# A change to a kernel

A Trainium2 kernel in Tile. Each change is traced through the code before it is run; then its result is given, and at the end why.

## The inputs

From the reference program:

~~~python
D_MODEL = 1024
BATCH = 1
SEQ = 256
DEPTH = 2
GRID_W = 64
CTX_LEN = 256
EPS = 1e-6
ROPE_THETA = 10000.0
A_HEADS = 4
A_DH = 64
A_W = A_HEADS * 2 * A_DH
Q_BLOCK = 128
B_GROUPS = 4
B_GW = 128
B_W = B_GROUPS * B_GW
POOL_WINDOWS = (2, 4, 8, 16)
C_HEADS = 8
C_DH = 64
C_W = C_HEADS * C_DH
NA_ROWS = 8
NA_COLS = 16
D_GROUPS = 4
D_GW = 128
D_W = D_GROUPS * D_GW
CHUNK = 128
N_BRANCH = 4
FFN_HIDDEN = ((8 * D_MODEL // 3 + 255) // 256) * 256
OFF_AQ = 0
OFF_AK = OFF_AQ + A_W
OFF_AV = OFF_AK + A_W
OFF_B = OFF_AV + A_W
OFF_CQ = OFF_B + B_W
OFF_CK = OFF_CQ + C_W
OFF_CV = OFF_CK + C_W
OFF_DU = OFF_CV + C_W
OFF_DV = OFF_DU + D_W
OFF_G = OFF_DV + D_W
IN_COLS = OFF_G + N_BRANCH * D_MODEL
BRANCH_WIDTHS = (A_W, B_W, C_W, D_W)
MIX_W = A_W + B_W + C_W + D_W
kernel_name = 'hybrid_gated_branch_diffusion_block'
_drawn_inputs = setup_inputs
def setup_inputs(seed: int = 0) -> dict:
    key = jax.random.key(seed)
    ks = jax.random.split(key, 24)
    f32 = jnp.float32
    D = D_MODEL
    L = DEPTH
    def nrm(k, shape, scale):
        return jax.random.normal(k, shape, f32) * scale
    return {
        'x': nrm(ks[0], (BATCH, SEQ, D), 1.0),
        'c': nrm(ks[1], (BATCH, D), 1.0),
        'ctx': nrm(ks[2], (BATCH, CTX_LEN, D), 1.0),
        'c_ctx': nrm(ks[3], (D,), 1.0),
        'w_mod': nrm(ks[4], (L, D, 6 * D), 0.5 * D ** -0.5),
        'b_mod': nrm(ks[5], (L, 6 * D), 0.02),
        'norm1_g': 1.0 + nrm(ks[6], (L, D), 0.02),
        'w_in': nrm(ks[7], (L, D, IN_COLS), D ** -0.5),
        'a_qk_g': 1.0 + nrm(ks[8], (L, 2, A_DH), 0.02),
        'a_lambda': nrm(ks[9], (L, 4, A_DH), 0.1),
        'a_subln_g': 1.0 + nrm(ks[10], (L, 2 * A_DH), 0.02),
        'b_pool_w': nrm(ks[11], (L, B_GROUPS, B_GW, B_GW), B_GW ** -0.5),
        'b_pool_s': 1.0 + nrm(ks[12], (L, B_W), 0.1),
        'c_qk_g': 1.0 + nrm(ks[13], (L, 2, C_DH), 0.02),
        'c_rpb': nrm(ks[14], (L, C_HEADS, 2 * NA_ROWS - 1, 2 * NA_COLS - 1), 0.5),
        'd_vn_g': 1.0 + nrm(ks[15], (L, D_W), 0.02),
        'd_ws': nrm(ks[16], (L, D_GROUPS, CHUNK, CHUNK), CHUNK ** -0.5),
        'd_bs': 1.0 + nrm(ks[17], (L, D_GROUPS, CHUNK), 0.02),
        'w_branch': nrm(ks[18], (L, MIX_W, D), A_W ** -0.5),
        'w_out': nrm(ks[19], (L, D, D), D ** -0.5),
        'norm2_g': 1.0 + nrm(ks[20], (L, D), 0.02),
        'w_gu': nrm(ks[21], (L, D, 2 * FFN_HIDDEN), D ** -0.5),
        'w_down': nrm(ks[22], (L, FFN_HIDDEN, D), FFN_HIDDEN ** -0.5),
    }
def setup_inputs(seed=0):
    import zlib
    import numpy as np
    out = dict(_drawn_inputs(seed))
    spreads = {}
    factors = {'norm1_g': 5.513,
     'a_qk_g': 8.0,
     'a_lambda': 8.0,
     'a_subln_g': 64.0,
     'b_pool_s': 2.809,
     'c_qk_g': 8.0,
     'c_rpb': 8.0,
     'd_vn_g': 8.0,
     'd_bs': 8.0,
     'norm2_g': 7.14}
    for name, (base, spread) in spreads.items():
        noise = np.random.default_rng([zlib.crc32(name.encode()), seed]).standard_normal(out[name].shape)
        drawn = base * np.exp(spread * noise) if base else spread * noise
        out[name] = __import__('jax').numpy.asarray(drawn.astype(out[name].dtype))
    for name, factor in factors.items():
        out[name] = (out[name] * factor).astype(out[name].dtype)
    return out
~~~

## The kernel

This version passes the check below. Parts that the changes do not touch are left out, as marked.

~~~python
import math
from contextlib import ExitStack
from itertools import islice
import numpy as np
import concourse.bass as bass
import concourse.tile as tile
from concourse import mybir
from concourse._compat import with_exitstack
F32 = mybir.dt.float32
F32R = mybir.dt.float32r
I32 = mybir.dt.int32
BF16 = mybir.dt.bfloat16
# ... lines 13 to 17 left out
P = 128
D = 1024
KD = D // P
SEQ = 256
CTX = 256
DEPTH = 2
GRID_W = 64
EPS = 1e-6
HID = 2816
NHT = HID // P
POOL_WINDOWS = (2, 4, 8, 16)
COL_A, COL_B, COL_C, COL_DU, COL_DV, COL_G = 0, 1536, 2048, 3584, 4096, 4608
OFF_AQ, OFF_AK, OFF_AV, OFF_CQ, OFF_CK, OFF_CV, OFF_DV = range(0, 7 * 512, 512)
OFF_B, OFF_DU, OFF_G = 0, 512, 1024
MASKED = -1.0e30
N_SLOT = 13
@with_exitstack
def hybrid_block(ctx: ExitStack, tc: tile.TileContext, t: dict, out: bass.AP):
# ... lines 36 to 38 left out
    wraw = ctx.enter_context(tc.tile_pool(name="wraw", bufs=4))
    wsp = ctx.enter_context(tc.tile_pool(name="wsp", bufs=3))
    slot = ctx.enter_context(tc.tile_pool(name="slot", bufs=N_SLOT))
    tmp = ctx.enter_context(tc.tile_pool(name="tmp", bufs=4))
    atp = ctx.enter_context(tc.tile_pool(name="atp", bufs=6))
    ptp = ctx.enter_context(tc.tile_pool(name="ptp", bufs=4))
    stk = ctx.enter_context(tc.tile_pool(name="stk", bufs=1))
# ... lines 46 to 57 left out
    def quad(name, shape):
        return ptp.tile(shape, F32, tag="q", name=name)
# ... lines 60 to 62 left out
        return atp.tile([P, 512], F32, tag="at", name=name)
    def new_slot(name, dt=F32):
        return slot.tile([P, 4, 512], dt, tag="S", name=name)
# ... lines 66 to 68 left out
    def new_pair(name, n_tok):
        if n_tok > SEQ:
            return new_slot(name + "_hi", F32R), new_slot(name + "_lo", F32R)
        both = slot.tile([P, 2, 4, SEQ], F32R, tag="S", name=name)
# ... lines 73 to 75 left out
    def weave(main, *fillers):
        owed = [0.0] * len(fillers)
        for _ in main:
            for n, (f, rate) in enumerate(fillers):
                owed[n] += rate
                while owed[n] >= 1.0:
                    owed[n] -= 1.0
                    if next(f, 0) is None:
                        continue
                    owed[n] = -1.0e9
    def drain(f):
        for _ in f:
            pass
    deferred = []
    def defer(f, wait):
        deferred.append([wait, f])
# ... lines 92 to 102 left out
    def lo_of(o, full, hi):
        return nc.vector.tensor_tensor(o, full, hi.bitcast(F32), op=ALU.subtract)
# ... lines 105 to 132 left out
        h = smb.tile([P, 32], F32, tag="nh", name="nr_h")[:, :n]
# ... lines 134 to 137 left out
        for _ in range(3):
# ... lines 139 to 150 left out
                wf = wraw.tile([P, 1024], F32, tag="wraw", name="w_mod")
# ... lines 152 to 165 left out
    def first_load(part):
        ws = []
        for k0 in range(0, KD, 4):
            w = slot.tile([P, 2, 4, 256], F32, tag="S", name="w_mod0")
            for v in range(2):
                nc.sync.dma_start(w[:, v], t["w_mod"][k0 // 4, 4 * v + part])
            ws.append(w)
        return ws
    def first_conditioning(part, ws):
        ps = aux("ps_mod")
        for k in range(KD):
            for v in range(2):
                j = 64 * v + 32 * (k % 2)
                mm(ps[j:j + 32, :256], csil[:, k, :], ws[k // 4][:, v, k % 4, :], k < 2, k >= KD - 2)
# ... lines 180 to 185 left out
        k0 = 2 * part
        for s in range(2):
            nc.vector.tensor_tensor(mcol[0][:, 0:2, s, k0:k0 + 2], view[:, s], bcol[0][:, 0:2, k0:k0 + 2], op=ALU.add)
    def gate_row(l, vec, s):
        g = quad("gate_row", [P, 2, 512])
        r = mscr[l, vec // 3, s * D:(s + 1) * D].rearrange("(o h n) -> o h n", o=1, h=2)
        nc.sync.dma_start(g, r.to_broadcast([P, 2, 512]))
        return g
    def split_weights(src, into=None):
        _, nk, nc_ = src.shape
        raw = wraw.tile([P, 1024], F32, tag="wraw", name="w_raw")
        rv = raw[:, :nk * nc_].rearrange("p (k n) -> p k n", k=nk)
        nc.sync.dma_start(rv, src)
        if into is None:
            hi = wsp.tile([P, 1024], F32R, tag="whi", name="w_hi")
            lo = wsp.tile([P, 1024], F32R, tag="wlo", name="w_lo")
            hv = hi[:, :nk * nc_].rearrange("p (k n) -> p k n", k=nk)
            lv = lo[:, :nk * nc_].rearrange("p (k n) -> p k n", k=nk)
        else:
            hv, lv = into
# ... lines 206 to 217 stand in the diff
            k0, hv, lv = held[order[n]]
            for i in group:
                for k in range(2):
                    ah, al = act(k0 + k, i)
                    mm(banks[i], ah, hv[:, k, :], n == 0 and k == 0, False)
                    mm(banks[i], ah, lv[:, k, :], False, False)
                    mm(banks[i], al, hv[:, k, :], False, n == n_k // 2 - 1 and k == 1)
                if n == n_k // 2 - 1:
                    consume(i, banks[i])
        up = list(range(n_k // 2))
        late = up[-2:] if pairs else []
        for n in up:
            into = kept() if first is not None and given is None and n < n_k // 2 - 2 else None
            hv, lv = split_weights(w[n, col // 512], into) if given is None else given[n]
            held.append((2 * n, hv, lv))
            flush(len(groups[0]) // 2)
            if n not in late:
                products(n, groups[0], up)
            yield
        for i in groups[0] if late else []:
            for n in late:
                products(n, [i], up)
            yield
        for group in groups[1:]:
            for n in up:
                flush(len(group) // 2)
                products(n, group, up[::-1] if not ahead else up)
                yield
    def by_token_wide(w, col, act, n_k, tiles, consume):
        banks = {i: bank(f"pw{i}") for i in tiles}
        for n in range(n_k // 2):
            c0 = col // 256
            raw = wraw.tile([P, 1024], F32, tag="wraw", name="w_raw")
            nc.sync.dma_start(raw.rearrange("p (c k n) -> p c k n", c=2, k=2),
                              w[n // 2, c0:c0 + 2, :, n % 2 * 2:n % 2 * 2 + 2].rearrange("c p k n -> p c k n"))
            hi = wsp.tile([P, 1024], F32R, tag="whi", name="w_hi")
            lo = wsp.tile([P, 1024], F32R, tag="wlo", name="w_lo")
            nc.scalar.copy(hi, raw)
            lo_of(lo, raw, hi)
            hv, lv = (x.rearrange("p (c k n) -> p c k n", c=2, k=2) for x in (hi, lo))
# ... lines 258 to 269 left out
    def split_pair(w, cols, n, kept=False, later=False):
# ... lines 271 to 274 left out
    def split_pair_now(w, cols, n, kept, later):
        raw = wraw.tile([P, 1024], F32, tag="wraw", name="w_raw")
# ... lines 277 to 279 left out
        if kept:
            both = slot.tile([P, 2, 1024], F32R, tag="S", name="keep")
            hi, lo = both[:, 0], both[:, 1]
        else:
            hi = wsp.tile([P, 1024], F32R, tag="whi", name="w_hi")
            lo = wsp.tile([P, 1024], F32R, tag="wlo", name="w_lo")
# ... lines 286 to 291 left out
    def by_token_pair(w, cols, act, n_k, tiles, consume, first=None, given=()):
        groups = [tiles] if first is None else [first, [i for i in tiles if i not in first]]
        banks = {i: bank(f"pg{i}") for i in tiles}
        held = []
        def products(n, group, begin, end):
            hv, lv = held[n]
            for i in group:
                o = banks[i].rearrange("p (c n) -> p c n", c=2)
                for k in range(2):
                    ah, al = act(2 * n + k, i)
                    mm(o, ah, hv[:, :, k, :], begin and k == 0, False)
                    mm(o, ah, lv[:, :, k, :], False, False)
                    latest[0] = mm(o, al, hv[:, :, k, :], False, end and k == 1).ins
                if end:
                    consume(i, banks[i])
        up = list(range(n_k // 2))
        for n in up:
            if n < len(given):
                held.append(given[n])
            else:
                held.append(split_pair(w, cols, n))
            flush(1)
            products(n, groups[0], n == 0, n == up[-1])
            yield
        for group in groups[1:]:
            for n in up:
                flush(1)
                products(n, group, n == 0, n == up[-1])
                yield
    def by_feature(w, col, act, n_k, n_tok, consume):
        ps = [bank(f"pf{j}")[:, :n_tok] for j in range(2)]
        for k0 in range(0, n_k, 4):
            hv, lv = split_weights(w[k0 // 4, col // 256])
            flush(2 if n_tok > SEQ else 1)
            for j in range(2):
                feature_products(ps[j], hv, lv, act, k0, n_k, j, 0, n_tok)
# ... lines 328 to 330 left out
    def feature_products(o, hv, lv, act, k0, n_k, j, a, b, begin=None, end=None):
        c = slice(j * P, (j + 1) * P)
        begin = k0 == 0 if begin is None else begin
        end = k0 + 4 == n_k if end is None else end
        for k in range(4):
            ah, al = act(k0 + k)
# ... lines 337 to 352 stand in the diff
                    feature_products(banks[n][j], hv, lv, act, k0, 8, j, SEQ, n_tok)
                yield
        for n, k0, hv, lv in held[::-1]:
            flush(2 if n_tok > SEQ else 1)
            for j in range(2):
                feature_products(banks[n][j], hv, lv, act, k0, 8, j, 0, SEQ, k0 == 4, k0 == 0)
            if n == 0 and k0 == 0:
                for m, (_, _, consume) in enumerate(cols):
                    for j in range(2):
                        consume(j, banks[m][j])
            yield
    def modulated(l, g_name, v_shift, v_scale, res):
        gcol = small("gcol", KD)
        nc.sync.dma_start(gcol, t[g_name][l])
        hs, ls = [], []
        n, ms, a = {}, {}, {}
        def squares(s, i, hf):
            if hf == 0:
                ms[s, i] = asmall("ms", 2)
# ... lines 372 to 383 stand in the diff
                ls.extend(new_slot(f"h_lo{i}", F32R) for i in range(2))
            if s not in a:
                a[s] = asmall("mod_a", KD)
            ka, kb = ks[0], ks[-1] + 1
            nc.vector.scalar_tensor_tensor(a[s][:, ka:kb], mcol[l][:, v_scale, s, ka:kb], 1.0, gcol[:, ka:kb], op0=ALU.add, op1=ALU.mult)
            for k0 in ks[::2]:
                pt = aux("ps_nT")
                for u in range(2):
                    for i in range(2):
                        nc.tensor.transpose(pt[:, u * 256 + i * P:u * 256 + (i + 1) * P], n[s, i][:, (k0 + u) * P:(k0 + u + 1) * P], ident)
                full = work("h_full")
                for u in range(2):
                    nc.scalar.activation(full[:, u * 256:(u + 1) * 256], pt[:, u * 256:(u + 1) * 256], AF.Identity,
                                         bias=mcol[l][:, v_shift, s, k0 + u:k0 + u + 1], scale=a[s][:, k0 + u:k0 + u + 1])
                fv = full.rearrange("p (u n) -> p u n", u=2)
                hd = hs[k0 // 4][:, k0 % 4:k0 % 4 + 2, s * 256:(s + 1) * 256]
                ld = ls[k0 // 4][:, k0 % 4:k0 % 4 + 2, s * 256:(s + 1) * 256]
                nc.scalar.copy(hd, fv)
                lo_of(ld, fv, hd)
        def put_tile(s, i, ks):
# ... lines 404 to 406 left out
            if s not in a:
                a[s] = asmall("mod_a", KD)
                nc.vector.scalar_tensor_tensor(a[s], mcol[l][:, v_scale, s], 1.0, gcol, op0=ALU.add, op1=ALU.mult)
            pts = [aux("ps_nT")[:, :2 * P] for _ in range(2)]
            full = work("h_full")
            t0 = s * 256 + i * P
            hd = hs[ks[0] // 4][:, :, t0:t0 + P]
            part = lambda u: (full[:, u * P:(u + 1) * P], pts[u // 2][:, u % 2 * P:(u % 2 + 1) * P],
                              a[s][:, ks[u]:ks[u] + 1], mcol[l][:, v_shift, s, ks[u]:ks[u] + 1])
            def turn():
                for u in range(4):
                    nc.tensor.transpose(part(u)[1], n[s, i][:, ks[u] * P:(ks[u] + 1) * P], ident)
# ... lines 419 to 423 left out
                for u in range(2, 4):
                    o, x, scale, shift = part(u)
                    nc.vector.scalar_tensor_tensor(o, x, scale, shift.to_broadcast([P, P]), op0=ALU.mult, op1=ALU.add)
            fv = full.rearrange("p (u n) -> p u n", u=4)
# ... lines 428 to 433 stand in the diff
    def moving_of(hs, ls, n_tok):
        return lambda k: (hs[k // 4][:, k % 4, :n_tok], ls[k // 4][:, k % 4, :n_tok])
    def qk_consumer(name, qk, op, row, which=None, wait=2, groups=((0, 1, 2, 3),)):
        ready = {}
        def consume(i, ps):
            group = [g for g in groups if i in g][0]
            n = awork("qn")
            nc.scalar.copy(n, ps)
            sq = work("sq")
            nc.scalar.activation(sq, ps, AF.Square, scale=0.125)
            if group not in ready:
                ready[group] = smb.tile([P, 32], F32, tag="ms", name="hms"), smb.tile([P, 32], F32, tag="rs", name="hrs"), []
            ms, rs_all, scales = ready[group]
            j = 8 * group.index(i)
            nc.vector.tensor_reduce(ms[:, j:j + 8], sq.rearrange("p (g d) -> p g d", g=8), axis=AX.X, op=ALU.add)
            rs = rs_all[:, j:j + 8]
            def scale():
                n3 = n.rearrange("p (g d) -> p g d", g=8)
                nc.vector.tensor_tensor(n3, n3, rs.unsqueeze(2).to_broadcast([P, 8, 64]), op=ALU.mult)
                if which is not None and i < 2:
                    cg, sg = op["rope", which]
                    w = work("qw")
                    for b in range(2):
                        sgb = sg[:, i, :].rearrange("p (a b e) -> p a b e", a=2, b=2)[:, :, b, :]
                        w4 = w.rearrange("p (g a b e) -> p g a b e", g=8, a=2, b=2)[:, :, :, b, :]
                        n4 = n.rearrange("p (g a b e) -> p g a b e", g=8, a=2, b=2)[:, :, :, 1 - b, :]
                        nc.vector.tensor_tensor(w4, n4, sgb.unsqueeze(1).to_broadcast([P, 8, 2, 16]), op=ALU.mult)
                    nc.vector.tensor_tensor(n3, n3, cg[:, i:i + 1, :].to_broadcast([P, 8, 64]), op=ALU.mult)
                    nc.vector.tensor_tensor(n, n, w, op=ALU.add)
                defer(flip, wait)
            def flip():
                if name not in qk:
                    qk[name] = new_slot(name)
                pt = aux("ps_qT")
                for f in range(4):
                    nc.tensor.transpose(pt[:, f * P:(f + 1) * P], n[:, f * P:(f + 1) * P], ident)
                o = qk[name][:, :, i * P:(i + 1) * P]
                if which is not None and i < 2:
                    nc.scalar.copy(o, pt.rearrange("p (f n) -> p f n", f=4))
                else:
                    nc.scalar.activation(o, pt.rearrange("p (f n) -> p f n", f=4), AF.Copy, scale=op["gqc"][:, row:row + 1])
            scales.append(scale)
            if len(scales) == len(group):
                rsqrt_rows(rs_all[:, :8 * len(group)], ms[:, :8 * len(group)])
                for f in scales:
                    defer(f, wait)
        return consume
# ... lines 481 to 486 left out
    def stacked(qT, kT, hp, n_q):
        qs = stk.tile([P, 2, 512], F32R, tag="qs", name="q_stack")[:, :, :n_q]
        ks = stk.tile([P, 2, 512], F32R, tag="ks", name="k_stack")
# ... lines 490 to 498 left out
    def score(o, parts, c, qt, k0, n_key):
        qs, ks, ql = parts
# ... lines 501 to 503 left out
    def diff_attention(qT, kT, v, tiles, y_hi, y_lo, nlam, gsub):
        nt = len(tiles)
        st = {}
        def keys(qt):
            return (0, 4) if qt < 2 else (2, 2)
        def scores(h, qt):
            k0, nk = keys(qt)
# ... lines 511 to 530 left out
        def flip(h, qt):
            nk = keys(qt)[1]
# ... lines 533 to 539 left out
        def values(h, qt):
            k0, nk = keys(qt)
# ... lines 542 to 549 left out
        def finish(h):
# ... lines 551 to 555 left out
            rs = asmall("u_rs", nt)
# ... lines 557 to 561 left out
        def put(h):
            u = st.pop(("y", h))
            pt = aux("ps_yT")[:, :nt * P]
            for qt in range(nt):
                nc.tensor.transpose(pt[:, qt * P:(qt + 1) * P], u[:, qt * P:(qt + 1) * P], ident)
            hd = y_hi[:, h, :nt * P]
            nc.scalar.activation(hd, pt, AF.Copy, scale=gsub)
            nc.vector.scalar_tensor_tensor(y_lo[:, h, :nt * P], pt, gsub, hd.bitcast(F32), op0=ALU.mult, op1=ALU.subtract)
# ... lines 570 to 572 left out
        end = (nt - 1)
# ... lines 574 to 588 left out
    def head_attention(l, qT, kT, v, tiles, y_hi, y_lo):
        st = {}
        def keys(qt):
            return (0, 4) if qt < 2 else (2, 2)
        def scores(h, qt):
            hp = h // 2
            k0, nk = keys(qt)
# ... lines 596 to 610 left out
        def flip(h, qt):
            nk = keys(qt)[1]
# ... lines 613 to 619 left out
        def values(hp, s):
            k0, nk = keys(2 * s)
            pts = [st.pop(("pT", 2 * hp + c, s)) for c in range(2)]
            po = aux("ps_co")[:, :256]
            for k in range(nk):
                for c in range(2):
                    h = 2 * hp + c
                    mm(po[64 * c:64 * c + 64, :], v[:, k0 + k, h * 64:(h + 1) * 64], pts[c][:, k, :], k == 0, k == nk - 1)
            hd = y_hi[:, hp, s * 256:s * 256 + 256]
            nc.scalar.copy(hd, po)
            lo_of(y_lo[:, hp, s * 256:s * 256 + 256], po, hd)
        def stack(hp):
            b = quad("bias", [P, 2, 6, 64])
# ... lines 633 to 635 left out
            st["bias"] = b
            st["parts"] = stacked(qT, kT, hp, len(tiles) * P)
        units = []
        for hp in range(4):
            units.append(("stack", hp))
            for s in range(len(tiles) // 2):
# ... lines 642 to 653 left out
    def load_res(src, name):
        r = slot.tile([P, 2, D], F32, tag="S", name=name)
        nc.sync.dma_start(r, src.rearrange("(i p) d -> p i d", p=P))
        return r
    xscr = dscr.tile([SEQ, D], F32, name="xscr")
    later = []
    def cond_steps():
        while later:
            yield from conditioning(*later[0])
# ... lines 663 to 668 stand in the diff
    for l in range(DEPTH):
        last = l == DEPTH - 1
        lam_init = 0.8 - 0.6 * math.exp(-0.3 * l)
        n_tok = SEQ if last else SEQ + CTX
        tiles = [0, 1] if last else [0, 1, 2, 3]
        streams = [0] if last else [0, 1]
        w_in, w_inf = t["w_in"][l], t["w_inf"][l]
        op = {}
        def small_operands():
# ... lines 678 to 691 left out
            turn = quad("turn", [P, 2, 2, 2, 64])
# ... lines 693 to 697 left out
        if l == 0:
            res = [load_res(t["x"], "res_x"), load_res(t["ctx"], "res_c")]
# ... lines 700 to 702 left out
            hs, ls, squares, norm, put = modulated(l, "norm1_g", 0, 1, res)
            for s in range(2):
                for i in range(2):
                    squares(s, i, 0)
                    squares(s, i, 1)
                    norm(s, i)
            def quarters():
                loaded = [first_load(0), first_load(1)]
                for part in range(4):
                    if part in (1, 2):
                        loaded.append(first_load(part + 1))
                    first_conditioning(part, loaded[part])
                    for s in range(2):
                        put(s, range(2 * part, 2 * part + 2))
# ... lines 717 to 719 left out
                        small_operands()
                    yield
            begin = quarters()
            next(begin)
        else:
# ... lines 725 to 731 stand in the diff
        def merge_by_token(n, br, yh, yl):
            if n == 0:
                acc.append(slot.tile([P, 2, D], F32, tag="S", name="acc"))
            if n == 3:
                for i in range(2):
                    h, lo = new_pair(f"ac{i}", n_tok)
                    ac_hi.append(h)
                    ac_lo.append(lo)
            for half_ in range(2):
                cols = slice(half_ * 512, half_ * 512 + 512)
# ... lines 742 to 745 left out
                yield from by_token_wide(w_inf, OFF_G + br * D + half_ * 512, st, KD, tiles, gate)
                def merge(i, ps):
                    a = acc[0][:, i, cols]
# ... lines 749 to 753 left out
                yield from by_token_wide(t["w_branch"][l, br:br + 1], half_ * 512,
                                         lambda k, i: (yh[:, k, i * P:(i + 1) * P], yl[:, k, i * P:(i + 1) * P]), 4, tiles, merge)
# ... lines 756 to 768 left out
        def merge_branch(n, br, yh, yl):
            if last:
# ... lines 771 to 774 left out
            if n == 3:
                for i in range(2):
                    h, lo = new_pair(f"ac{i}", n_tok)
                    ac_hi.append(h)
                    ac_lo.append(lo)
            for d0 in range(0, KD, 2):
# ... lines 781 to 784 left out
                yield from by_feature(w_inf, OFF_G + br * D + d0 * P, mv, KD, n_tok, gate)
# ... lines 786 to 797 left out
                yield from by_feature(t["w_branch"][l, br:br + 1], d0 * P,
                                      lambda k: (yh[:, k, :n_tok], yl[:, k, :n_tok]), 4, n_tok, merge)
        qk = {}
        wait = 2
        def mixing():
# ... lines 803 to 806 left out
            lpr = work("lpr")[:, :128].rearrange("p (a d) -> p a d", a=2)
            av4 = al.rearrange("p (a b) d -> p a b d", a=2)
            nc.vector.tensor_tensor(lpr, av4[:, :, 0, :], av4[:, :, 1, :], op=ALU.mult)
            nc.vector.tensor_reduce(lp, lpr, axis=AX.X, op=ALU.add)
            nc.scalar.activation(lp, lp, AF.Exp)
# ... lines 812 to 818 stand in the diff
                if n:
                    mixing()
                yield from part
        weave(a_proj(), (begin, 1.0 if l == 0 else 1.3))
        ya_hi, ya_lo = new_pair("ya", n_tok)
        def a_attn():
            while deferred:
                yield
            yield from diff_attention(qk["aq"], qk["ak"], qk["av"], tiles, ya_hi, ya_lo, op["nlam"], op["gsub"])
        def d_branch():
            vD = new_slot("vD")
            mix = quad("mix", [P, 2, 4, P])
# ... lines 831 to 833 left out
            def dv_consumer(i, ps):
# ... lines 835 to 837 left out
                rs = small("drs", 1)
                rsqrt_eps(rs, ms)
                nc.vector.tensor_scalar_mul(vD[:, i, :], ps, rs)
            yield from by_token(w_in, OFF_DV, st, KD, tiles, dv_consumer)
            yd_hi, yd_lo = new_pair("yd", n_tok)
            for g0 in (0, 2):
                uD = quad("uD", [P, 2, 512])
                yield from by_feature(w_inf, OFF_DU + g0 * P, mv, KD, n_tok,
                                      lambda j, ps: nc.scalar.copy(uD[:, j, :n_tok], ps))
                for g in (g0, g0 + 1):
                    ps = aux("ps_sv")[:, :n_tok]
                    for i in tiles:
                        mm(ps[:, i * P:(i + 1) * P], vD[:, i, g * P:(g + 1) * P], wst[:, g, :], True, True)
                    y = work("yd")[:, :n_tok]
                    nt = len(tiles)
# ... lines 853 to 855 left out
                    nc.scalar.copy(yd_hi[:, g, :n_tok], y)
# ... lines 857 to 863 left out
        def c_proj():
            yield from by_token(w_in, OFF_CQ, st, KD, tiles, qk_consumer("cq", qk, op, 4, None, wait, (tuple(tiles),)))
            yield from by_token(w_in, OFF_CK, st, KD, [0, 1, 2, 3], qk_consumer("ck", qk, op, 5, None, wait))
            yield from by_token(w_in, OFF_CV, st, KD, [0, 1, 2, 3], keep_consumer("cv", qk))
        weave(c_proj(), (f, 0.6 if last else 1.5))
        drain(f)
# ... lines 870 to 875 left out
        def b_products():
            yb.extend(new_pair("yb", n_tok))
            held = slot.tile([P, 4, SEQ + P], F32, tag="S", name="pool_c")
# ... lines 879 to 884 left out
                    bufs = slot.tile([P, 3, 2, SEQ + 16], F32, tag="S", name="pool")
# ... lines 886 to 903 left out
            def project(pair):
                yb_hi, yb_lo = yb[:2]
                both = aux("ps_pw") if ns == 1 else None
                for g in pair:
                    ps = aux("ps_pw") if ns > 1 else both[:, g % 2 * SEQ:g % 2 * SEQ + SEQ]
# ... lines 909 to 911 left out
            for g0 in (2, 0):
                cs = [window(g0), window(g0 + 1)]
                yield from by_feature(w_inf, OFF_B + g0 * P, mv, KD, n_tok, lambda j, ps: cs[j](j, ps))
            yb.append(project)
        def b_merge():
            for n, pair in enumerate(((2, 3), (0, 1))):
                defer(lambda pair=pair: yb[2](pair), n + 1)
            yield from merge_branch(2, 1, yb[0], yb[1])
        f = c_attn()
        if last:
            weave(b_products(), (f, 0.9))
            weave(merge_branch(1, 0, ya_hi, ya_lo), (f, 0.9))
            weave(b_merge(), (f, 0.9))
        else:
            weave(merge_branch(1, 0, ya_hi, ya_lo), (f, 2.0))
            drain(f)
            weave(b_products(), (cond, 0.85))
            weave(b_merge(), (cond, 0.85))
        drain(f)
        weave(merge_branch(3, 2, yc_hi, yc_lo), (cond, 0.85))
# ... lines 932 to 956 stand in the diff
                def consume(i, ps):
                    s, ii = i // 2, i % 2
                    y = work("rs_y")
                    nc.vector.tensor_tensor(y, ps, rows[s][:, nh, :], op=ALU.mult)
                    rr = res[s][:, ii, nh * 512:(nh + 1) * 512]
                    nc.vector.tensor_tensor(rr, rr, y, op=ALU.add)
                    if not final:
                        return
                    if nxt is None:
                        nc.sync.dma_start(out[i * P:(i + 1) * P, nh * 512:(nh + 1) * 512], rr)
                    else:
                        nxt[2](s, ii, nh)
                return consume
# ... lines 970 to 979 stand in the diff
                first_pairs.append(both)
                for _ in range(4):
                    next(products)
                low()
                norm(0, 0)
                for _ in range(3):
                    next(products)
                a, b = (put.tile(0, 0, range(k0, k0 + 4)) for k0 in (0, 4))
                a[0](), b[0]()
                a[1](), a[2](), a[3](), b[1](), b[2](), b[3](), a[4]()
                next(products)
                b[4]()
                norm(0, 1)
                first_pairs.append(split_pair(t["w_gu"][l], (0, NHT // 2), 3))
                drain(products)
                for _ in range(3):
                    next(g)
                a, b = (put.tile(0, 1, range(k0, k0 + 4)) for k0 in (0, 4))
                a[0](), b[0]()
                a[1](), a[2](), a[3](), b[1](), b[2](), a[4]()
                behind.extend([b[3]().ins, b[4]().ins])
                for _ in range(5):
                    next(g)
        if l == 0:
# ... lines 1004 to 1022 stand in the diff
                hid = []
                def act_h(k, i):
                    x = hid[k // 4]
                    return x[:, k % 4, 0, i * P:(i + 1) * P], x[:, k % 4, 1, i * P:(i + 1) * P]
                for h0 in range(p0, p1, 2):
                    if (h0 - p0) % 4 == 0:
                        hid.append(slot.tile([P, 4, 2, n_tok], F32R, tag="S", name="hid"))
                    prods = {}
                    def gated(i, ps):
                        sl = work("silu")[:, :256]
                        nc.scalar.activation(sl, ps[:, :256], AF.Silu)
                        if not prods:
                            prods["both"] = awork("prod")
                        p_ = prods["both"][:, i * 256:i * 256 + 256]
                        nc.vector.tensor_tensor(p_, sl, ps[:, 256:], op=ALU.mult)
                    def turn(prods=prods, x=hid[-1], j=(h0 - p0) % 4):
                        pt = aux("ps_hT")
                        pr = prods["both"]
# ... lines 1041 to 1044 left out
                        hd = x[:, j:j + 2, 0, :]
                        nc.scalar.copy(hd, pv)
                        lo_of(x[:, j:j + 2, 1, :], pv, hd)
                    yield from by_token_pair(t["w_gu"][l], (h0 // 2, NHT // 2 + h0 // 2), st2, KD, tiles, gated,
                                             [0] if h0 == 0 else None, first_pairs if h0 == 0 else ())
# ... lines 1050 to 1056 stand in the diff
                def act_h(k, i):
                    x = hid[k // per]
                    return x[:, k % per, 0, i * P:(i + 1) * P], x[:, k % per, 1, i * P:(i + 1) * P]
                for h0 in range(p0, p1, 2):
                    sl = {}
                    if (h0 - p0) % per == 0:
                        hid.append(slot.tile([P, per, 2, n_tok], F32R, tag="S", name="hid"))
                    def act(j, ps):
                        sl[j] = work("silu")[:, :n_tok]
                        nc.scalar.activation(sl[j], ps, AF.Silu)
                    def prod(j, ps):
                        h = h0 - p0 + j
                        nc.vector.tensor_tensor(sl[j], sl[j], ps, op=ALU.mult)
                        hd = hid[h // per][:, h % per, 0, :]
                        nc.scalar.copy(hd, sl[j])
# ... lines 1072 to 1105 stand in the diff
    nf = 16
    inv = (f(10000.0) ** (-np.arange(nf, dtype=f) / f(nf))).astype(f)
    ar = (tok // GRID_W).astype(f)[:, None] * inv
    ac = (tok % GRID_W).astype(f)[:, None] * inv
    ang = np.concatenate([ar, ar, ac, ac], axis=-1).astype(f)
# ... lines 1111 to 1115 left out
    col = np.arange(GRID_W)
    w0 = np.clip(col - 8, 0, GRID_W - 16)
    ok = (col[None, :] >= w0[:, None]) & (col[None, :] < w0[:, None] + 16)
# ... lines 1119 to 1125 left out
def _laid_out(i):
    a = {k: np.asarray(v) for k, v in i.items()}
    f = np.float32
    col8 = lambda v: v.reshape(DEPTH, KD, P).transpose(0, 2, 1)
    col4 = lambda v: v.reshape(DEPTH, 4, P).transpose(0, 2, 1)
    cc = np.stack([a["c"][0], a["c_ctx"]], axis=-1).reshape(KD, P, 2).transpose(1, 0, 2)
    swap = lambda v: v.reshape(DEPTH, 2, 2, 16)[:, :, ::-1].reshape(DEPTH, 64)
    aqk, cqk = a["a_qk_g"], a["c_qk_g"]
    qk = np.stack([aqk[:, 0], swap(aqk[:, 0]), aqk[:, 1], swap(aqk[:, 1]), cqk[:, 0], cqk[:, 1]], axis=1)
    col = np.arange(GRID_W)
    dc = np.clip(col[None, :] - col[:, None] + 15, 0, 30)
# ... lines 1137 to 1139 left out
    def pieces(w, nk, nc_):
        m, k, n = w.shape
        return w.reshape(m, k // (nk * P), nk, P, n // nc_, nc_).transpose(0, 1, 4, 3, 2, 5)
    by_token = lambda w: pieces(w, 2, 512)
    by_feature = lambda w: pieces(w, 4, 256)
    w_in = a["w_in"]
# ... lines 1146 to 1170 left out
~~~

## The check

Each version is built for the chip and then run in the instruction-level simulator with its race detector on. The run must end, and the outputs must be finite and agree with the reference within bounds. A version can fail by a data race, a semaphore race, a deadlock, NaN or inf, wrong values, a read of memory that it has not written, or a refusal by the build. The simulator fills memory that was never written with NaN and refuses most reads of bytes that still belong to an earlier tile. Tile gives a tile its slot at its first write; tiles of one tag take their slots in the order in which the code first writes them, while other ready work may be reordered; a deadlock over slots is found when the kernel is built.

## Change 1, to the kernel above

~~~diff
--- before.py
+++ after.py
@@ -206,12 +206,21 @@
         nc.scalar.copy(hv, rv)
         lo_of(lv, rv, hv)
         return hv, lv
+    def split_steps(src, into=None):
+        _, nk, nc_ = src.shape
+        raw = wraw.tile([P, 1024], F32, tag="wraw", name="w_raw")
+        rv = raw.rearrange("p (k n) -> p k n", k=nk)
+        nc.sync.dma_start(rv, src)
+        if into is None:
+            into = wsp.tile([P, 1024], F32R, tag="whi", name="w_hi"), wsp.tile([P, 1024], F32R, tag="wlo", name="w_lo")
+        hv, lv = (x.rearrange("p (k n) -> p k n", k=nk) for x in into)
+        return (hv, lv), lambda: nc.scalar.copy(hv, rv), lambda: lo_of(lv, rv, hv)
     behind = []
     def kept():
         both = slot.tile([P, 2, 2, 512], F32R, tag="S", name="keep")
         return both[:, 0], both[:, 1]
     def by_token(w, col, act, n_k, tiles, consume, first=None, ahead=False, pairs=False, given=None):
-        groups = [tiles] if first is None else [first, [i for i in tiles if i not in first]]
+        groups = [tiles] if first is None else first if isinstance(first[0], list) else [first, [i for i in tiles if i not in first]]
         banks = {i: bank(f"pt{i}") for i in tiles}
         held = []
         def products(n, group, order):
@@ -337,16 +346,12 @@
             mm(o[:, a:b], hv[:, k, c], ah[:, a:b], begin and k == 0, False)
             mm(o[:, a:b], hv[:, k, c], al[:, a:b], False, False)
             mm(o[:, a:b], lv[:, k, c], ah[:, a:b], False, end and k == 3)
-    def by_feature_pair(cols, act, n_tok):
+    def by_feature_pair(cols, act, n_tok, given):
         banks = [[bank(f"pf{j}")[:, :n_tok] for j in range(2)] for _ in cols]
         held = []
         for n, (w, col, _) in enumerate(cols):
             for k0 in (0, 4):
-                into = None
-                if n == 0:
-                    kept = slot.tile([P, 2, 4, 256], F32R, tag="S", name="keep")
-                    into = kept[:, 0], kept[:, 1]
-                hv, lv = split_weights(w[k0 // 4, col // 256], into)
+                hv, lv = given[len(held)]
                 held.append((n, k0, hv, lv))
                 flush(2 if n_tok > SEQ else 1)
                 for j in range(2):
@@ -372,12 +377,16 @@
             c = slice(hf * 512, hf * 512 + 512)
             nc.scalar.activation(work("n_sq"), res[s][:, i, c], AF.Square, scale=1.0 / math.sqrt(D), accum_out=ms[s, i][:, hf:hf + 1])
         def norm(s, i):
+            norm_of(s, i)()
+        def norm_of(s, i):
             m = ms[s, i]
             rs = asmall("rs", 1)
             nc.vector.scalar_tensor_tensor(rs, m[:, 0:1], EPS, m[:, 1:2], op0=ALU.add, op1=ALU.add)
             nc.gpsimd.tensor_tensor(rs, rs, half[:, :1], op=ALU.pow)
-            n[s, i] = quad("n_tok", [P, D])
-            nc.vector.tensor_scalar_mul(n[s, i], res[s][:, i, :], rs)
+            def norm_apply():
+                n[s, i] = quad("n_tok", [P, D])
+                nc.vector.tensor_scalar_mul(n[s, i], res[s][:, i, :], rs)
+            return norm_apply
         def put(s, ks):
             if not hs:
                 hs.extend(new_slot(f"h_hi{i}", F32R) for i in range(2))
@@ -428,6 +437,7 @@
             return (turn, scalar_half, vector_half, lambda: nc.scalar.copy(hd, fv),
                     lambda: lo_of(ls[ks[0] // 4][:, :, t0:t0 + P], fv, hd))
         put.tile = put_tile
+        norm.of = norm_of
         return hs, ls, squares, norm, put
     def stationary_of(hs, ls):
         return lambda k, i: (hs[k // 4][:, k % 4, i * P:(i + 1) * P], ls[k // 4][:, k % 4, i * P:(i + 1) * P])
@@ -663,6 +673,7 @@
             done.add(later.pop(0))
     cond = cond_steps()
     done = set()
+    ak_done, ak_products = [], []
     def need(l, gi):
         while (l, gi) not in done:
             next(cond)
@@ -725,7 +736,7 @@
             small_operands()
             hs, ls = begin_next
             nc.sync.dma_start(xscr.rearrange("(i p) d -> p i d", p=P), res[0])
-            begin = put_x
+            begin = iter(())
         st = stationary_of(hs, ls)
         mv = moving_of(hs, ls, n_tok)
         acc, ac_hi, ac_lo = [], [], []
@@ -812,7 +823,12 @@
             nc.vector.tensor_tensor(nlam, lp[:, 1:2], lp[:, 0:1], op=ALU.subtract)
             nc.vector.tensor_scalar(nlam, nlam, 1.0, -lam_init, op0=ALU.mult, op1=ALU.add)
         def a_proj():
-            yield from by_token(w_in, OFF_AK, st, KD, [0, 1, 2, 3], qk_consumer("ak", qk, op, 2, 1, wait, ((2, 3), (0, 1)) if last else ((0, 1, 2, 3),)), None if l == 0 else [2, 3], True)
+            keys_done = qk_consumer("ak", qk, op, 2, 1, wait, ((2, 3), (0, 1)) if last else ((0, 1, 2, 3),))
+            if last:
+                ak_done.append(keys_done)
+                yield from ak_products[0]
+            else:
+                yield from by_token(w_in, OFF_AK, st, KD, [0, 1, 2, 3], keys_done)
             queries = by_token(w_in, OFF_AQ, st, KD, tiles, qk_consumer("aq", qk, op, 0, 0, wait, (tuple(tiles),)))
             values = by_token(w_in, OFF_AV, st, KD, [0, 1, 2, 3], keep_consumer("av", qk))
             for n, part in enumerate((values, queries) if last else (queries, values)):
@@ -932,25 +948,56 @@
         res = [load_res(t["x"] if l == 0 else xscr, "res_x")]
         if not last:
             res.append(load_res(t["ctx"], "res_c"))
-        def boundary(nxt):
-            _, _, squares, norm, put = nxt
-            def ctx_steps():
-                for _ in range(3):
-                    yield
-                for i in range(2):
-                    norm(1, i)
-                for k0 in range(0, KD, 2):
-                    yield
-                    put(1, range(k0, k0 + 2))
-                yield
-            def x_steps():
-                for i in range(2):
-                    norm(0, i)
-                yield
-                for k0 in range(0, KD, 2):
-                    put(0, range(k0, k0 + 2))
-                    yield
-            return ctx_steps(), x_steps()
+        def stream_by_stream(products, nxt, g, srcs, given):
+            norm, put = nxt[3].of, nxt[4].tile
+            ks = range(0, 4), range(4, 8)
+            def split(n):
+                both, hi, lo = split_steps(srcs[n], split_slot() if n == 0 else None)
+                given.append(both)
+                return hi, lo
+            def split_slot():
+                both = slot.tile([P, 2, 1024], F32R, tag="S", name="keep")
+                return both[:, 0], both[:, 1]
+            with tc.manual_schedule(engines={mybir.EngineType.PE, mybir.EngineType.DVE, mybir.EngineType.Activation}):
+                hi0, lo0 = split(0)
+                hi0()
+                for _ in range(4):
+                    next(products)
+                lo0()
+                hi1, lo1 = split(1)
+                hi1()
+                norm(1, 0)()
+                for _ in range(4):
+                    next(products)
+                lo1()
+                apply = norm(1, 1)
+                a, b = (put(1, 0, k) for k in ks)
+                a[0](), b[0]()
+                a[1](), a[2](), apply(), a[3](), a[4](), b[1](), b[2](), b[3](), b[4]()
+                for _ in range(4):
+                    next(products)
+                a, b = (put(1, 1, k) for k in ks)
+                a[0](), b[0]()
+                apply = norm(0, 0)
+                a[1](), a[2](), apply(), a[3](), a[4](), b[1](), b[2](), b[3]()
+                for _ in range(2):
+                    next(products)
+                hi2, lo2 = split(2)
+                hi2()
+                hi3, lo3 = split(3)
+                for _ in range(2):
+                    next(products)
+                b[4](), lo2()
+                apply = norm(0, 1)
+                a, b = (put(0, 0, k) for k in ks)
+                a[0](), b[0]()
+                next(g)
+                a[1](), a[2](), apply(), a[3](), hi3(), lo3(), a[4](), b[1](), b[2](), b[3](), b[4]()
+                next(g)
+                a, b = (put(0, 1, k) for k in ks)
+                a[0](), b[0]()
+                a[1](), a[2](), b[1](), b[2](), a[3](), a[4](), b[3](), b[4]()
+                next(g)
         def residual(vec, nxt):
             rows = {s: gate_row(l, vec, s) for s in streams}
             def consumer(nh, final):
@@ -970,10 +1017,9 @@
             return consumer
         if l == 0:
             need(0, 1)
-        by_stream = None if last else [2, 3]
+        by_stream = [[2], [3], [0], [1]]
         nxt = modulated(l, "norm2_g", 3, 4, res)
         cons = residual(2, nxt)
-        ctx_steps, x_steps = boundary(nxt)
         def tile_by_tile(products, g, first_pairs, norm, put):
             with tc.manual_schedule(engines={mybir.EngineType.PE, mybir.EngineType.DVE, mybir.EngineType.Activation}):
                 both, low = split_pair(t["w_gu"][l], (0, NHT // 2), 2, True, True)
@@ -1004,19 +1050,15 @@
             need(0, 2)
         act_o = stationary_of(ac_hi, ac_lo)
         weave(by_token(t["w_out"][l], 0, act_o, KD, tiles, cons(0, True)))
+        last_parts = [split_weights(t["w_out"][l, n, 1], kept() if n < 2 else None) for n in range(4)]
+        last_products = by_token(t["w_out"][l], 512, act_o, KD, tiles, cons(1, True), [0] if last else by_stream, given=last_parts)
         if last:
-            last_parts = [split_weights(t["w_out"][l, n, 1], kept() if n < 2 else None) for n in range(4)]
-            last_products = by_token(t["w_out"][l], 512, act_o, KD, tiles, cons(1, True), [0], given=last_parts)
             first_pairs = [split_pair(t["w_gu"][l], (0, NHT // 2), n, True) for n in range(2)]
-            norm_put = nxt[3:]
-        else:
-            weave(by_token(t["w_out"][l], 512, act_o, KD, tiles, cons(1, True), by_stream), (ctx_steps, 1.0))
-            drain(ctx_steps)
+        norm2 = nxt
         hs2, ls2 = nxt[:2]
         mv2 = moving_of(hs2, ls2, n_tok)
-        nxt = None if last else modulated(l + 1, "norm1_g", 0, 1, res)
-        cons = residual(5, nxt)
-        ctx_next, x_next = boundary(nxt) if not last else (None, None)
+        if last:
+            cons = residual(5, None)
         def swiglu_by_token(first_pairs):
             st2 = stationary_of(hs2, ls2)
             for p0, p1 in ((0, 14), (14, NHT)):
@@ -1050,7 +1092,7 @@
                     defer(lambda turn=turn: in_order(latest[0], turn), 2)
                 for nh in range(2):
                     yield from by_token(t["w_down"][l, p0 // 2:p1 // 2], nh * 512, act_h, p1 - p0, tiles, cons(nh, p1 == NHT))
-        def swiglu():
+        def swiglu(given, ends):
             for p0, p1 in ((0, 14), (14, NHT)):
                 per = 2 if n_tok > SEQ else 4
                 hid = []
@@ -1072,34 +1114,35 @@
                         lo_of(hid[h // per][:, h % per, 1, :], sl[j], hd)
                     cols = [(t["w_gu"][l], h0 * P, act), (t["w_gu"][l], HID + h0 * P, prod)]
                     if h0 == 0 and not last:
-                        yield from by_feature_pair(cols, mv2, n_tok)
+                        yield from by_feature_pair(cols, mv2, n_tok, given)
                     else:
                         for w, col, consume in cols:
                             yield from by_feature(w, col, mv2, KD, n_tok, consume)
                 for nh in range(2):
                     end = p1 == NHT
-                    if end and nh and not last:
-                        need(1, 0)
-                        at_end[0] = True
-                    yield from by_token(t["w_down"][l, p0 // 2:p1 // 2], nh * 512, act_h, p1 - p0, tiles,
-                                        cons(nh, end), by_stream if nh and end else None)
-        at_end = [False]
-        def ctx_late():
-            while not at_end[0]:
-                yield
-            yield from ctx_next
+                    if end and nh:
+                        parts = [split_weights(t["w_down"][l, p0 // 2 + n, 1], kept() if n < 2 else None) for n in range(4)]
+                        ends.append(by_token(t["w_down"][l, p0 // 2:p1 // 2], 512, act_h, p1 - p0, tiles, cons(1, True), by_stream, given=parts))
+                        return
+                    yield from by_token(t["w_down"][l, p0 // 2:p1 // 2], nh * 512, act_h, p1 - p0, tiles, cons(nh, end))
         if last:
             g = swiglu_by_token(first_pairs)
-            tile_by_tile(last_products, g, first_pairs, *norm_put)
+            tile_by_tile(last_products, g, first_pairs, *norm2[3:])
             drain(g)
         else:
-            late = ctx_late()
-            g = swiglu()
-            weave(islice(g, 8), (x_steps, 1.5))
-            weave(g, (cond, 0.85), (late, 1.0))
-            drain(late)
+            given, ends = [], []
+            g = swiglu(given, ends)
+            w_gu = t["w_gu"][l]
+            stream_by_stream(last_products, norm2, g, [w_gu[k, c] for c in (0, NHT // 2) for k in (0, 1)], given)
+            nxt = modulated(l + 1, "norm1_g", 0, 1, res)
+            cons = residual(5, nxt)
+            weave(g, (cond, 0.85))
+            need(1, 0)
             drain(cond)
-            begin_next, put_x = nxt[:2], x_next
+            parts, w_next = [], t["w_in"][l + 1]
+            ak_products.append(by_token(w_next, OFF_AK, stationary_of(*nxt[:2]), KD, [0, 1, 2, 3], lambda i, ps: ak_done[0](i, ps), [2, 3], True, given=parts))
+            stream_by_stream(ends[0], nxt, ak_products[0], [w_next[n, OFF_AK // 512] for n in range(4)], parts)
+            begin_next = nxt[:2]
 def _shape_constants():
     f = np.float32
     tok = np.arange(SEQ)
~~~

### Trace

1. Hunks in order.
- `split_steps`: new DMA and split helper, tags `wraw`, `whi`, `wlo`.
- `by_token`: `first` may be a list of groups.
- `by_feature_pair`: weights come from `given`.
- `norm_of`: splits a norm into rs and apply; the apply writes tag `q`.
- `norm.of`, `ak_done` and `ak_products` are new names.
- Layer 1 `begin` becomes empty.
- `a_proj`: layer 1 continues a started generator.
- `boundary` becomes `stream_by_stream`, with manual order on PE, DVE and ACT.
- `by_stream` becomes `[[2],[3],[0],[1]]`.
- `last_parts` and `last_products` now also serve layer 0.
- `swiglu` stops before its last product and leaves a generator in `ends`; the tail calls `stream_by_stream` twice.

2. Are there exactly 16 yields for the 4+4+4+2+2 calls of `next(products)`? n_k = 8 gives `up` = 0..3. `late` is empty because `pairs` is False. Group [2] yields four times, and [3], [0], [1] four each: 16. `consume` runs at nexts 4, 8, 12 and 16 for tiles 2, 3, 0, 1. The second call uses `w_down` with p0=14, p1=22, so n_k = 8 again. The counts match.

3. Is each statistic there before its norm? Tile 2 is (s=1, ii=0). Its hf=0 square comes from the column-0 product and hf=1 from next 4; `norm(1, 0)()` follows. `norm(1, 1)` follows next 8, `norm(0, 0)` next 12, `norm(0, 1)` next 16. Each apply precedes the turns that read its `n`: (1,1) is applied inside put(1,0), (0,0) inside put(1,1), (0,1) inside put(0,0). `turn` looks up `n[s, i]` only when it runs, so no key is missing.

4. Weight order. The sources are `w_gu[k, c]` for c in (0, 11), k in (0, 1). `by_feature_pair` walks n=0 with k0=0,4, then n=1 at HID//256 = 11. `given[len(held)]` takes 0,1,2,3 before each append. Shape [P,4,256] is 1024 elements, as the view wants. For w_in the source is `w_next[n, 1]`, [P,2,512], equal to `w[n, col // 512]` with OFF_AK = 512. The `w_down` parts at index 7+n, column 1, match the slice taken from p0//2 = 7.

5. Is a split read before it is written? hi0/lo0 and hi1 precede next 8, lo1 precedes next 9, hi2 precedes next 15, and lo2 precedes the first `next(g)`. The three `next(g)` calls read parts 0, 1, 2. Part 3 is written after the first of them and read only at the fourth step, outside the block. This closes.

6. Which token columns do those three steps read? The first pass of `by_feature_pair` covers SEQ..n_tok, the context, and the key product starts with group [2, 3]. Both context tiles are complete in hi and lo once `b[4](), lo2()` is issued, before `next(g)`. The x columns are read only after the block. The key consumer fires at step 4, after `ak_done.append(keys_done)`, so `ak_done[0]` exists.

7. Can `wsp` (3 per tag) deadlock? `last_parts[2]`, `last_parts[3]` and split 1 fill it. Splits 2 and 3 need two slots. Groups after the first use `up[::-1]`, so for tile 1, held[3] is last read at next 13 and held[2] at next 14. `hi2()` is issued after next 14 and hi3 later. The releases stand earlier in PE order, so the fixed orders form no cycle. The given weights then hold one S slot and all three of each tag until the second pass or the key product has read them; no later split comes before that.

8. S slots, 13 of them. First call: res 2, ac hi and lo 4, kept 2, split slot 1, h 4. That is 13 exactly. The FFN then: res 2, h 4, hid 14/2 = 7, again 13; the split slot must be gone by the last hid. `by_feature_pair` finishes within h0=0 and the seventh hid comes at h0=12, so it is. Second call: res 2, hid 8/2 = 4, kept 2, split 1, new h 4 = 13; the old h was last read at h0=20. Could some hidden persistent tile take a slot? The earlier kernel already reached 2+4+7 = 13 in this FFN and passes, which leaves no room for one.

9. Tag `q`, 4 slots. Two gate rows, n(1,0) and n(1,1) fill it. Row 1 is last read at next 8. The n(1,0) turns are issued before n(0,0) is applied. n(0,1) is applied after next 16, where row 0 ends, and after the n(1,1) turns. Closed in program order.

10. PSUM. Each pair of put tiles takes four `aux` tiles, as `tile_by_tile` does with its a and b. Every new `a[0](), b[0]()` comes after halves 1 and 2 of the pair before. The product generator has four banks; the four that `g` opens are first written after the consume of next 16. How `aux` and `bank` are declared is left out.

11. `tmp`, 4 slots. The widest moment keeps b's `h_full` of (1,1) over nexts 13 to 16 while tile 1's `rs_y` and `n_sq` pass: three at most. `wraw` holds at most raw2 and raw3 together. No shortage.

12. Late binding. `last_products` fixes `cons(1, True)` of the old residual before `cons` is rebound. The three swiglu steps never touch `cons`; later ones use residual(5). `res` in `consume` is read while l is still 0. `hs2` is the same list that `put` extends. `act_h` keeps the second `hid` after `return`.

13. Conditioning. `need(0, 2)` stands before the norm2 puts and before the now later residual(5). `need(1, 0)` and `drain(cond)` stand before the norm1 puts read `mcol[1]`. The empty `begin` in layer 1 loses nothing, since all x columns were put; `weave` takes 0 from it and stops asking.

14. Forecast. No fault was found. The riskiest access is the 13th S slot in the first call, closed by the exact count and by `kept() if n < 2`. What remains is risk in unseen pool sizes and the small tiles. The version should pass.

Verdict before the run: it passes the check (chance of passing: 84 in 100).

### Result

The version passed the check.

## Why change 1 passed

A near version deadlocked:

~~~text
DeadlockException: Deadlock detected!
Tile n_tok_5327 (needed by I-5328, InstTensorScalarPtr from kernel.py::388) is waiting for a slot of tag 'q' of pool 'ptp' (bufs=4); all of that tag's slots are held by gate_row_5099, gate_row_5101, gate_row_5275, gate_row_5277.
Tile w_mod_5712 (needed by I-5713, InstDMACopy from kernel.py::152) is waiting for a slot of tag 'wraw' of pool 'wraw' (bufs=4); all of that tag's slots are held by w_mod_5682, w_raw_5319, w_raw_5445, w_raw_5472.
If the tiles on a line above must be live at the same time, raise bufs= for their tag or give some of them another tag.
  line 1212, in kernel: build(nc, arrays)
  line 1205, in build: with tile.TileContext(nc) as tc:
~~~

From that version to this one (the hunks that bear on the fault; 2 others are left out):

~~~diff
--- before.py
+++ after.py
@@ -1061,6 +1058,6 @@
         hs2, ls2 = nxt[:2]
         mv2 = moving_of(hs2, ls2, n_tok)
-        nxt = None if last else modulated(l + 1, "norm1_g", 0, 1, res)
-        cons = residual(5, nxt)
+        if last:
+            cons = residual(5, None)
         def swiglu_by_token(first_pairs):
             st2 = stationary_of(hs2, ls2)
@@ -1138,4 +1135,6 @@
             w_gu = t["w_gu"][l]
             stream_by_stream(last_products, norm2, g, [w_gu[k, c] for c in (0, NHT // 2) for k in (0, 1)], given)
+            nxt = modulated(l + 1, "norm1_g", 0, 1, res)
+            cons = residual(5, nxt)
             weave(g, (cond, 0.85))
             need(1, 0)
~~~

The place that decides this is tag `q` of pool `ptp`, with four slots. `residual` loads its gate rows when it is called: `rows = {s: gate_row(l, vec, s) for s in streams}`, two quads in layer 0. `residual(2, nxt)` holds two at the start of the first `stream_by_stream`, and n(1,0) makes three. n(1,1) is written only after the eighth `next(products)`, where the context row is last read.

The context row is released only after the consume at the eighth `next(products)`, yet `norm(1, 0)()` is written before that in the fixed PE, DVE and ACT order. What keeps this right is that `cons = residual(5, nxt)` now stands after `stream_by_stream(last_products, ...)`.

The near version called it before. Its message lists four holders of `q`: `gate_row_5099`, `gate_row_5101`, `gate_row_5275` and `gate_row_5277`. The last two are likely the rows of `residual(5, nxt)`, and the waiting `n_tok_5327` is likely n(1,0). DVE stops there, the consumes behind it never free the first rows, and the later rows wait for products after the block. The `wraw` line likely follows from that stall.

The slot rule comes from the stated check, the count from the code, the holders from the message. The two hunks left out are not shown.

On a chip. No chip run of this version is shown, and a pass in the simulator leaves that open.

The trace in hindsight. Step 9 decided it: `q` has room for its gate rows and token tiles. Its "Two gate rows, n(1,0) and n(1,1) fill it" overstates what is live at once: row 1 is last read at next 8, before n(1,1) is applied, so only three of the four overlap. The reasons are incomplete: step 9 never says why only two rows are live, and step 13 mentions "the now later residual(5)" only for conditioning. Step 14 ranked the 13th S slot as riskiest; the near run broke on `q`.

Step 11 is false in "`wraw` holds at most raw2 and raw3 together". Its loads run on DMA, outside the manual engines, and the near message lists three `w_raw` holders at once, so up to four slots can be held.

Steps 10 and 11 rested on the unprinted `aux`, `bank` and `work`. Step 8 excluded a hidden persistent tile by the earlier kernel's own count of 13. The pass settles the slot doubts for this build.

To carry over. When a phase is put under a fixed engine order, count the slots held by every helper that allocates at its call, such as gate rows loaded for a later phase, up to the first new tile of that tag. Check that each needed release stands earlier in that order.
